# A change to a kernel

A Trainium2 kernel in Tile for eight cores. Each change is traced through the code before it is run; then its result is given, and at the end why.

## The inputs

From the reference program:

~~~python
D_MODEL = 1024
BATCH = 1
SEQ = 1024
DEPTH = 2
N_MIXERS = 2
N_A_LAYERS = (DEPTH + N_MIXERS - 1) // N_MIXERS
N_B_LAYERS = DEPTH // N_MIXERS
SSM_EXPAND = 2
D_INNER = SSM_EXPAND * D_MODEL
HEAD_DIM = 64
N_HEADS = D_INNER // HEAD_DIM
N_GROUPS = 4
HEADS_PER_GROUP = N_HEADS // N_GROUPS
D_STATE = 128
SSM_CONV = 4
CONV_DIM = D_INNER + 2 * N_GROUPS * D_STATE
D_IN_PROJ = 2 * D_INNER + 2 * N_GROUPS * D_STATE + N_HEADS
CHUNK = 128
DT_MIN = 0.001
DT_MAX = 0.1
CONV_KERNEL = 31
D_FF = -(-8 * D_MODEL // (3 * 256)) * 256
EPS = 1e-5
kernel_name = "hybrid_ssd_conformer_trunk"
_drawn_inputs = setup_float32
def setup_float32(seed: int = 0) -> dict:
    key = jax.random.key(0)
    ks = iter(jax.random.split(key, 40))
    def nrm(shape, scale):
        return jax.random.normal(next(ks), shape, jnp.float32) * scale
    na, nb = N_A_LAYERS, N_B_LAYERS
    x = nrm((BATCH, SEQ, D_MODEL), 1.0)
    u = jax.random.uniform(next(ks), (na, N_HEADS), jnp.float32)
    dt0 = jnp.exp(u * (math.log(DT_MAX) - math.log(DT_MIN)) + math.log(DT_MIN))
    dt0 = jnp.maximum(dt0, 1e-4)
    ssm_dt_bias = dt0 + jnp.log(-jnp.expm1(-dt0))
    ssm_a_log = jnp.log(jax.random.uniform(next(ks), (na, N_HEADS), jnp.float32, 1.0, 16.0))
    return {
        "x": x,
        "ssm_norm": 1.0 + nrm((na, D_MODEL), 0.05),
        "ssm_w_in": nrm((na, D_MODEL, D_IN_PROJ), D_MODEL ** -0.5),
        "ssm_conv_w": nrm((na, SSM_CONV, CONV_DIM), SSM_CONV ** -0.5),
        "ssm_conv_b": nrm((na, CONV_DIM), 0.02),
        "ssm_dt_bias": ssm_dt_bias,
        "ssm_a_log": ssm_a_log,
        "ssm_d": 1.0 + nrm((na, N_HEADS), 0.1),
        "ssm_gate_norm": 1.0 + nrm((na, D_INNER), 0.05),
        "ssm_w_out": nrm((na, D_INNER, D_MODEL), D_INNER ** -0.5),
        "cv_norm": 1.0 + nrm((nb, D_MODEL), 0.05),
        "cv_w_pw1": nrm((nb, D_MODEL, 2 * D_MODEL), D_MODEL ** -0.5),
        "cv_b_pw1": nrm((nb, 2 * D_MODEL), 0.02),
        "cv_dw_w": nrm((nb, CONV_KERNEL, D_MODEL), CONV_KERNEL ** -0.5),
        "cv_dw_b": nrm((nb, D_MODEL), 0.02),
        "cv_ln_g": 1.0 + nrm((nb, D_MODEL), 0.05),
        "cv_ln_b": nrm((nb, D_MODEL), 0.02),
        "cv_w_pw2": nrm((nb, D_MODEL, D_MODEL), D_MODEL ** -0.5),
        "cv_b_pw2": nrm((nb, D_MODEL), 0.02),
        "ffn_norm": 1.0 + nrm((DEPTH, D_MODEL), 0.05),
        "ffn_w_gate": nrm((DEPTH, D_MODEL, D_FF), D_MODEL ** -0.5),
        "ffn_w_up": nrm((DEPTH, D_MODEL, D_FF), D_MODEL ** -0.5),
        "ffn_w_down": nrm((DEPTH, D_FF, D_MODEL), D_FF ** -0.5),
        "final_norm": 1.0 + nrm((D_MODEL,), 0.05),
    }
def setup_float32(seed=0):
    import zlib
    import numpy as np
    out = dict(_drawn_inputs(seed))
    spreads = {}
    factors = {'cv_norm': 2.73, 'cv_b_pw1': 6.642, 'cv_dw_b': 11.923, 'cv_ln_b': 7.398, 'cv_b_pw2': 4.492}
    for name, (base, spread) in spreads.items():
        noise = np.random.default_rng([zlib.crc32(name.encode()), seed]).standard_normal(out[name].shape)
        drawn = base * np.exp(spread * noise) if base else spread * noise
        out[name] = __import__('jax').numpy.asarray(drawn.astype(out[name].dtype))
    for name, factor in factors.items():
        out[name] = (out[name] * factor).astype(out[name].dtype)
    return out
def setup_inputs():
    return {k: jnp.asarray(v).astype(jnp.bfloat16) for k, v in setup_float32(0).items()}
~~~

## The kernel

This version passes the check below. Lines that stand in the diff are not repeated here, as marked.

~~~python
from concourse import mybir
import concourse.bass as bass
BF = mybir.dt.bfloat16
F32 = mybir.dt.float32
AF = mybir.ActivationFunctionType
# ... lines 6 to 12 stand in the diff
        "cv_dw_b": (None, ALL8),
        "ssm_gate_norm": (None, ALL8),
        "ssm_dt_bias": (None, ALL8),
        "ssm_a_log": (None, ALL8),
        "ssm_d": (None, ALL8),
    }
def kernel(tc, ins, outs):
    nc = tc.nc
    out = outs[0]
    V, S, T, G = nc.vector, nc.scalar, nc.tensor, nc.gpsimd
    pid = nc.sync.partition_id()
    grp = pid // 2
    from contextlib import ExitStack
    with ExitStack() as st:
        const = st.enter_context(tc.sbuf_pool(name="const", bufs=1))
        wring = st.enter_context(tc.sbuf_pool(name="wring", bufs=RING))
        main = st.enter_context(tc.sbuf_pool(name="main", bufs=1))
        ident = const.tile([128, 128], BF, name="ident")
# ... lines 31 to 53 stand in the diff
        ps_cm = tc.sbuf_pool(name="psub", bufs=1)
# ... lines 55 to 73 stand in the diff
        prow(32, 8, ins["cv_ln_g"][0, :].rearrange("(k p) -> k p", p=128))
        prow(40, 8, ins["cv_ln_b"][0, :].rearrange("(k p) -> k p", p=128))
        prow(48, 16, ins["cv_b_pw1"][0, :].rearrange("(k p) -> k p", p=128))
        prow(64, 31, ins["cv_dw_w"][0, :, :])
        prow(95, 1, ins["cv_dw_b"][:, :])
        prow(96, 2, ins["ssm_gate_norm"][0, :].rearrange("(k p) -> k p", p=128))
        cb, cw = ins["ssm_conv_b"], ins["ssm_conv_w"]
        nc.sync.dma_start(out=pv[98:100, :], in_=cb[0, bass.ds(pid * 256, 256)].rearrange("(k p) -> k p", p=128))
        nc.sync.dma_start(out=pv[100:101, :], in_=cb[:, bass.ds(grp * 128 + 2048, 128)])
        nc.sync.dma_start(out=pv[101:102, :], in_=cb[:, bass.ds(grp * 128 + 2560, 128)])
        nc.sync.dma_start(out=pv[102:106, :], in_=cw[0, :, bass.ds(pid * 256, 128)])
# ... lines 85 to 97 stand in the diff
        for i in range(4):
            specs.append((("wo", i), ins["ssm_w_out"][0, i * 512:(i + 1) * 512, :].rearrange("(k p) c -> p k c", p=128), (4, 1024)))
        def ffn_specs(l):
            for c in range(6):
                n = 512 if c < 5 else 256
                for nm, src in (("g", "ffn_w_gate"), ("u", "ffn_w_up")):
                    specs.append(((nm, l, c), ins[src][l, :, c * 512:c * 512 + n].rearrange("(k p) c -> p k c", p=128), (8, n)))
                specs.append((("d", l, c), ins["ffn_w_down"][l, c * 512:c * 512 + n, :].rearrange("(k p) c -> p k c", p=128), (n // 128, 1024)))
        ffn_specs(0)
        for i in range(4):
            specs.append((("p1", i), None, (8, 512)))
        for i in range(2):
            specs.append((("p2", i), ins["cv_w_pw2"][0, i * 512:(i + 1) * 512, :].rearrange("(k p) c -> p k c", p=128), (4, 1024)))
        ffn_specs(1)
        W = {}
        nxt = [0]
        def pump():
            if nxt[0] >= len(specs):
                return
            key, ap, shp = specs[nxt[0]]
            nxt[0] += 1
            t = wring.tile([128, shp[0], shp[1]], BF, name="wt", tag="wt")
            if key[0] == "p1":
                i = key[1]
                for hh in range(2):
                    nc.sync.dma_start(out=t[:, :, hh * 256:(hh + 1) * 256],
                                      in_=ins["cv_w_pw1"][0, :, hh * 1024 + i * 256: hh * 1024 + (i + 1) * 256].rearrange("(k p) c -> p k c", p=128))
            else:
                nc.sync.dma_start(out=t[:], in_=ap)
            W[key] = t
        for _ in range(RING):
            pump()
        pvp = ps1.tile([128, 128], BF, name="pvp", tag="tp")
# ... lines 131 to 166 stand in the diff
            p = ps1.tile([128, 512], F32, name="ip", tag="ip")
# ... lines 168 to 192 stand in the diff
        T.matmul(csp[:, 1, :], ones[:], af, start=True, stop=True)
        cst = pa.tile([128, 2, 32], F32, name="cst")
        V.tensor_copy(out=cst[:], in_=csp[:])
        dec = pa.tile([128, 2, 32], F32, name="dec")
        V.tensor_tensor(dec[:, 0, :], cst[:, 1, :], cst[:, 0, :], OP.subtract)
        V.tensor_copy(out=dec[:, 1, :], in_=cst[:, 1, :])
# ... lines 199 to 290 stand in the diff
                p = pg.tile([128, 512], F32, name="pg_t", tag="g" if g % 2 else "u")
# ... lines 292 to 330 stand in the diff
                put = pg.tile([128, 4, 128], F32, name="put", tag="u")
                for nm, p in (("g", pgt), ("u", put)):
                    for j in range(nb):
# ... lines 334 to 357 stand in the diff
            pa_t = pg.tile([128, 2, 128], F32, name="pa_t", tag="g")
            pg_t = pg.tile([128, 2, 128], F32, name="pg_t", tag="u")
            for p, off in ((pg_t, 256), (pa_t, 0)):
                for j in range(2):
# ... lines 362 to 417 stand in the diff
~~~

## The check

Each version is built for the chip and then run in the instruction-level simulator with its race detector on. The run must end, and the outputs must be finite and agree with the reference within bounds. A version can fail by a data race, a semaphore race, a deadlock, NaN or inf, wrong values, a read of memory that it has not written, or a refusal by the build. The simulator fills memory that was never written with NaN and refuses most reads of bytes that still belong to an earlier tile. Tile gives a tile its slot at its first write; tiles of one tag take their slots in the order in which the code first writes them, while other ready work may be reordered; a deadlock over slots is found when the kernel is built.

## Change 1, to the kernel above

~~~diff
--- before.py
+++ after.py
@@ -6,7 +6,7 @@
 OP = mybir.AluOpType
 ALL8 = ("core_a", "core_b", "hbm")
 EPS = 1e-5
-RING = 14
+RING = 13
 def input_shard_spec():
     return {
         "cv_dw_w": (None, None, ALL8),
@@ -31,23 +31,32 @@
         ones = const.tile([128, 128], BF, name="ones")
         umask = const.tile([128, 128], BF, name="umask")
         G.memset(ones[:], 1.0)
+        onesf = const.tile([128, 128], F32, name="onesf")
+        G.memset(onesf[:], 1.0)
+        mones = const.tile([128, 128], BF, name="mones")
+        G.memset(mones[:], -1.0)
         mhalf = const.tile([128, 128], F32, name="mhalf")
         G.memset(mhalf[:], -0.5)
         def rsq(dst, src, n):
             G.tensor_scalar(dst, src, 1.0 / n, EPS, OP.mult, OP.add)
             G.tensor_tensor(dst, dst, mhalf[:, :dst.shape[1]], OP.pow)
         G.affine_select(out=ident[:], in_=ones[:], pattern=[[-1, 128]], compare_op=OP.is_equal, fill=0.0, base=0, channel_multiplier=1)
+        identf = const.tile([128, 128], F32, name="identf")
+        G.affine_select(out=identf[:], in_=onesf[:], pattern=[[-1, 128]], compare_op=OP.is_equal, fill=0.0, base=0, channel_multiplier=1)
         G.affine_select(out=umask[:], in_=ones[:], pattern=[[1, 128]], compare_op=OP.is_ge, fill=0.0, base=0, channel_multiplier=-1)
+        mneg = const.tile([128, 4, 128], BF, name="mneg")
+        G.memset(mneg[:], 0.0)
+        G.affine_select(out=mneg[:], in_=mneg[:], pattern=[[0, 4], [1, 128]], compare_op=OP.is_ge, fill=-30000.0, base=0, channel_multiplier=-1)
         a2a_f = main.tile([128, 8, 129], F32, name="a2a_f")
         cin = main.tile([128, 32 + 1024], BF, name="cin")
-        cT = main.tile([128, 8, 128], BF, name="cT")
-        cc_cm = tc.collective(replica_groups=[list(range(8))], shared_outs=[a2a_f[:], cin[:, 32:], cT[:]], sems=3)
+        cT_f = main.tile([128, 8, 70], F32, name="cT_f")
+        cc_cm = tc.collective(replica_groups=[list(range(8))], shared_outs=[a2a_f[:], cin[:, 32:], cT_f[:]], sems=3)
         cc = cc_cm.__enter__()
         x = ins["x"]
         pv = const.tile([128, 128], BF, name="pv")
         V.memset(pv[:], 0.0)
         def prow(row, n, ap):
-            nc.scalar.dma_start(out=pv[row:row + n, :], in_=ap)
+            G.dma_start(out=pv[row:row + n, :], in_=ap)
         wing = ins["ssm_w_in"]
         pa_cm = ExitStack()
         pa = pa_cm.enter_context(tc.sbuf_pool(name="pa", bufs=1))
@@ -55,19 +64,17 @@
         psub = ps_cm.__enter__()
         ps1 = pa_cm.enter_context(tc.psum_pool(name="ps1", bufs=2))
         xts = []
-        for t in range(8):
+        win = psub.tile([128, 8, 772], BF, name="win")
+        def lx(t, eng):
             xt = psub.tile([128, 1024], BF, name="xt", bufs=8)
-            nc.sync.dma_start(out=xt[:], in_=x[0, t * 128:(t + 1) * 128, :])
+            eng.dma_start(out=xt[:], in_=x[0, t * 128:(t + 1) * 128, :])
             xts.append(xt)
-        win = psub.tile([128, 8, 772], BF, name="win")
         def lw(lo, n, src0):
             nc.sync.dma_start(out=win[:, :, lo:lo + n],
                               in_=wing[0, :, bass.ds(src0, n)].rearrange("(k p) c -> p k c", p=128))
-        lw(768, 4, pid * 4 + 5120)
-        lw(512, 128, grp * 128 + 4096)
-        lw(640, 128, grp * 128 + 4608)
-        lw(256, 256, pid * 256 + 2048)
-        lw(0, 256, pid * 256)
+        for t in range(4):
+            lx(t, nc.sync if t % 2 == 0 else nc.scalar)
+        small = const.tile([128, 3, 4], BF, name="small")
         prow(0, 8, ins["ssm_norm"][0, :].rearrange("(k p) -> k p", p=128))
         prow(8, 16, ins["ffn_norm"][:, :].rearrange("l (k p) -> (l k) p", p=128))
         prow(24, 8, ins["cv_norm"][0, :].rearrange("(k p) -> k p", p=128))
@@ -85,13 +92,19 @@
         nc.sync.dma_start(out=pv[106:110, :], in_=cw[0, :, bass.ds(pid * 256 + 128, 128)])
         nc.sync.dma_start(out=pv[110:114, :], in_=cw[0, :, bass.ds(grp * 128 + 2048, 128)])
         nc.sync.dma_start(out=pv[114:118, :], in_=cw[0, :, bass.ds(grp * 128 + 2560, 128)])
-        small = const.tile([128, 3, 4], BF, name="small")
+        lw(256, 256, pid * 256 + 2048)
+        for t in range(4, 8):
+            lx(t, nc.sync if t % 2 == 0 else nc.scalar)
+        lw(512, 128, grp * 128 + 4096)
+        lw(640, 128, grp * 128 + 4608)
+        lw(768, 4, pid * 4 + 5120)
+        lw(0, 256, pid * 256)
         for i, nm in enumerate(("ssm_dt_bias", "ssm_a_log", "ssm_d")):
-            nc.scalar.dma_start(out=small[:, i, :], in_=ins[nm][0:1, :].partition_broadcast(128) if False else ins[nm][0, :].partition_broadcast(128))
+            G.dma_start(out=small[:, i, :], in_=ins[nm][0, :].partition_broadcast(128))
         gfin = const.tile([128, 1024], BF, name="gfin")
-        nc.scalar.dma_start(out=gfin[:], in_=ins["final_norm"][:].partition_broadcast(128))
-        bpw2 = const.tile([128, 1024], BF, name="bpw2")
-        nc.scalar.dma_start(out=bpw2[:], in_=ins["cv_b_pw2"][0, :].partition_broadcast(128))
+        G.dma_start(out=gfin[:], in_=ins["final_norm"][:].partition_broadcast(128))
+        bpw2 = const.tile([1, 1024], BF, name="bpw2")
+        G.dma_start(out=bpw2[:], in_=ins["cv_b_pw2"][:, :])
         xown = main.tile([128, 1024], BF, name="xown")
         nc.sync.dma_start(out=xown[:], in_=x[0, bass.ds(pid * 128, 128), :])
         specs = []
@@ -131,36 +144,43 @@
         T.transpose(pvp[:], pv[:], ident[:])
         prm = const.tile([128, 128], F32, name="prm")
         V.tensor_copy(out=prm[:], in_=pvp[:])
+        prb = const.tile([128, 128], BF, name="prb")
+        V.tensor_copy(out=prb[:], in_=pvp[:])
+        Dch = pa.tile([128, 2], F32, name="Dch")
+        V.tensor_copy(out=Dch[0:64, :], in_=small[0:64, 2, 0::2])
+        V.tensor_copy(out=Dch[64:128, :], in_=small[64:128, 2, 1::2])
+        def bc(ap, n):
+            return ap.unsqueeze(2).broadcast_to([ap.shape[0], ap.shape[1], n])
+        def bcm(ap, n):
+            return ap.unsqueeze(1).broadcast_to([ap.shape[0], n, ap.shape[1]])
+        xT = psub.tile([128, 8, 1024], BF, name="xT")
+        r8 = pa.tile([128, 8], F32, name="r8")
+        rbc = psub.tile([128, 1024], F32, name="rbc")
         diag = psub.tile([128, 4, 4, 128], BF, name="diag")
-        for b in range(4):
-            for j in range(4):
-                G.tensor_scalar(diag[:, b, j, :], ident[:], prm[:, 102 + 4 * b + j:103 + 4 * b + j], None, OP.mult)
-        for k in range(8):
-            G.tensor_scalar(win[:, k, :], win[:, k, :], prm[:, k:k + 1], None, OP.mult)
-        xT = psub.tile([128, 8, 1024], BF, name="xT")
-        for t in range(8):
-            junk = psub.tile([128, 1024], BF, name="junk", bufs=2)
-            ss = pa.tile([128, 1], F32, name="ss", bufs=2)
-            S.activation(junk[:], xts[t][:], AF.Square, accum_out=ss[:])
-            rr = pa.tile([128, 1], F32, name="rr", bufs=2)
-            rsq(rr[:], ss[:], 1024)
-            V.tensor_scalar(xts[t][:], xts[t][:], rr[:], None, OP.mult)
-            tp = ps1.tile([128, 8, 128], BF, name="tp", tag="tp")
-            for k in range(8):
-                T.transpose(tp[:, k, :], xts[t][:, k * 128:(k + 1) * 128], ident[:])
-            if t % 2:
-                S.copy(xT[:, :, t * 128:(t + 1) * 128], tp[:])
-            else:
-                V.tensor_copy(out=xT[:, :, t * 128:(t + 1) * 128], in_=tp[:])
-        dtp = ps1.tile([128, 8, 4], F32, name="dtp", tag="sm", bufs=1)
-        for t in range(8):
-            for k in range(8):
-                T.matmul(dtp[:, t, :], xT[:, k, t * 128:(t + 1) * 128], win[:, k, 768:772], start=(k == 0), stop=(k == 7))
-        dt = pa.tile([128, 8, 4], F32, name="dt")
-        V.tensor_tensor(dt[:], dtp[:], small[:, 0, :].unsqueeze(1).broadcast_to([128, 8, 4]), OP.add)
-        S.activation(dt[:], dt[:], AF.Softplus)
+        dD = pa.tile([128, 2, 128], BF, name="dD")
         raw = psub.tile([128, 4, 1028], BF, name="raw")
         V.memset(raw[:, :, 0:4], 0.0)
+        for hf in range(2):
+            rp = ps1.tile([128, 512], F32, name="rp", tag="sm", bufs=1)
+            for t in range(4 * hf, 4 * hf + 4):
+                tp = ps1.tile([128, 8, 128], BF, name="tp", tag="tp")
+                for k in range(8):
+                    T.transpose(tp[:, k, :], xts[t][:, k * 128:(k + 1) * 128], ident[:])
+                V.tensor_tensor(xT[:, :, t * 128:(t + 1) * 128], tp[:], bc(prb[:, 0:8], 128), OP.mult)
+                junk = psub.tile([128, 1024], BF, name="junk", bufs=2)
+                ss = pa.tile([128, 1], F32, name="ss", bufs=2)
+                S.activation(junk[:], xts[t][:], AF.Square, accum_out=ss[:])
+                rsq(r8[:, t:t + 1], ss[:], 1024)
+                dr = psub.tile([128, 128], F32, name="dr", bufs=2)
+                G.tensor_tensor(dr[:], identf[:], r8[:, t:t + 1].broadcast_to([128, 128]), OP.mult)
+                T.matmul(rp[:, (t % 4) * 128:(t % 4 + 1) * 128], onesf[:], dr[:], start=True, stop=True)
+            S.copy(rbc[:, hf * 512:(hf + 1) * 512], rp[:])
+            if hf == 0:
+                for b in range(4):
+                    for j in range(4):
+                        V.tensor_scalar(diag[:, b, j, :], ident[:], prm[:, 102 + 4 * b + j:103 + 4 * b + j], None, OP.mult)
+                for b in range(2):
+                    V.tensor_scalar(dD[:, b, :], ident[:], Dch[:, b:b + 1], None, OP.mult)
         act = pa.tile([128, 4, 1024], BF, name="act")
         zs = pa.tile([128, 2, 1024], BF, name="zs")
         def inproj(col, hf):
@@ -168,25 +188,44 @@
             for k in range(8):
                 T.matmul(p[:], win[:, k, col:col + 128], xT[:, k, hf * 512:(hf + 1) * 512], start=(k == 0), stop=(k == 7))
             return p
-        for b, col in ((2, 512), (3, 640), (0, 256), (1, 384)):
-            for hf in range(2):
-                p = inproj(col, hf)
-                V.tensor_copy(out=raw[:, b, 4 + hf * 512:4 + (hf + 1) * 512], in_=p[:])
-            for hf in range(2):
-                p = ps1.tile([128, 512], F32, name="ip", tag="ip")
-                for j in range(4):
-                    o = 1 + j + hf * 512
-                    T.matmul(p[:], diag[:, b, j, :], raw[:, b, o:o + 512], start=(j == 0), stop=(j == 3))
-                S.activation(act[:, b, hf * 512:(hf + 1) * 512], p[:], AF.Silu, bias=prm[:, 98 + b:99 + b])
-        for b in range(2):
-            for hf in range(2):
-                p = inproj(b * 128, hf)
-                S.activation(zs[:, b, hf * 512:(hf + 1) * 512], p[:], AF.Silu)
+        def proj_conv(b, hf):
+            p = inproj((256, 384, 512, 640)[b], hf)
+            V.tensor_tensor(raw[:, b, 4 + hf * 512:4 + (hf + 1) * 512], p[:], rbc[:, hf * 512:(hf + 1) * 512], OP.mult)
+        def conv(b, hf):
+            p = ps1.tile([128, 512], F32, name="ip", tag="ip")
+            for j in range(4):
+                o = 1 + j + hf * 512
+                T.matmul(p[:], diag[:, b, j, :], raw[:, b, o:o + 512], start=(j == 0), stop=(j == 3))
+            S.activation(act[:, b, hf * 512:(hf + 1) * 512], p[:], AF.Silu, bias=prm[:, 98 + b:99 + b])
+        def zproj(b, hf):
+            p = inproj(b * 128, hf)
+            zr = psub.tile([128, 512], BF, name="zr", bufs=2)
+            V.tensor_tensor(zr[:], p[:], rbc[:, hf * 512:(hf + 1) * 512], OP.mult)
+            S.activation(zs[:, b, hf * 512:(hf + 1) * 512], zr[:], AF.Silu)
+        dt = pa.tile([128, 8, 4], F32, name="dt")
+        order = [(b, hf) for hf in range(2) for b in (0, 1, 2, 3)]
+        proj_conv(*order[0])
+        for i in range(1, 8):
+            proj_conv(*order[i])
+            conv(*order[i - 1])
+            if i == 5:
+                dtp = ps1.tile([128, 8, 4], F32, name="dtp", tag="sm", bufs=1)
+                for t in range(8):
+                    for k in range(8):
+                        T.matmul(dtp[:, t, :], xT[:, k, t * 128:(t + 1) * 128], win[:, k, 768:772], start=(k == 0), stop=(k == 7))
+                V.tensor_tensor(dt[:], dtp[:], bc(r8[:], 4), OP.mult)
+                V.tensor_tensor(dt[:], dt[:], bcm(small[:, 0, :], 8), OP.add)
+                S.activation(dt[:], dt[:], AF.Softplus)
+        zproj(0, 0)
+        conv(*order[7])
+        zproj(1, 0)
+        zproj(0, 1)
+        zproj(1, 1)
         nea = pa.tile([128, 4], F32, name="nea")
         S.activation(nea[:], small[:, 1, :], AF.Exp)
         V.tensor_scalar(nea[:], nea[:], -1.0, None, OP.mult)
         a = pa.tile([128, 8, 4], BF, name="a")
-        V.tensor_tensor(a[:], dt[:], nea[:].unsqueeze(1).broadcast_to([128, 8, 4]), OP.mult)
+        V.tensor_tensor(a[:], dt[:], bcm(nea[:], 8), OP.mult)
         csp = ps1.tile([128, 2, 32], F32, name="csp", tag="sm", bufs=1)
         af = a[:].rearrange("p z h -> p (z h)")
         T.matmul(csp[:, 0, :], umask[:], af, start=True, stop=True)
@@ -199,92 +238,97 @@
         S.activation(dec[:], dec[:], AF.Exp)
         dtd = pa.tile([128, 32], F32, name="dtd")
         V.tensor_tensor(dtd[:], dec[:, 0, :], dt[:].rearrange("p z h -> p (z h)"), OP.mult)
-        Dch = pa.tile([128, 2], F32, name="Dch")
-        V.tensor_copy(out=Dch[0:64, :], in_=small[0:64, 2, 0::2])
-        V.tensor_copy(out=Dch[64:128, :], in_=small[64:128, 2, 1::2])
         ysf = pa.tile([128, 8, 129], F32, name="ysf")
         ysend = ysf[:].bitcast(BF)
-        Sf = pa.tile([128, 256], F32, name="Sf")
         ps_cm.__exit__(None, None, None)
         ch = pa_cm.enter_context(tc.sbuf_pool(name="ch", bufs=2, reuse_waits="tile"))
-        ps2_cm = tc.psum_pool(name="ps2", bufs=1)
-        ps2 = ps2_cm.__enter__()
-        Sb = None
+        ps2 = pa_cm.enter_context(tc.psum_pool(name="ps2", bufs=1))
+        ssp = ps1.tile([128, 8], F32, name="ssp", tag="sm", bufs=1)
+        Sb = Sf = None
+        h4 = lambda ap: ap.rearrange("p (h c) -> p h c", h=4)
         for z in range(8):
             zz = slice(z * 128, (z + 1) * 128)
             hz = slice(z * 4, z * 4 + 4)
+            aU = ch.tile([128, 4, 128], BF, name="aU", bufs=3)
+            G.tensor_tensor(aU[:], bcm(umask[:], 4), bc(a[:, z, :], 128), OP.mult)
             tt = ps1.tile([128, 3, 128], BF, name="tt", tag="tp")
             for i in range(3):
-                T.transpose(tt[:, i, :], act[:, (0, 1, 2)[i], zz], ident[:])
+                T.transpose(tt[:, i, :], act[:, i, zz], ident[:])
             btok = ch.tile([128, 128], BF, name="btok")
             S.copy(btok[:], tt[:, 2, :])
             xv = tt[:, 0:2, :].rearrange("p b (h c) -> p (b h) c", h=2)
+            xd = ch.tile([128, 4, 64], BF, name="xd")
+            V.tensor_tensor(xd[:], xv, bc(dtd[:, hz], 64), OP.mult)
             xdt = ch.tile([128, 4, 64], BF, name="xdt")
-            V.tensor_tensor(xdt[:], xv, dt[:, z, :].unsqueeze(2).broadcast_to([128, 4, 64]), OP.mult)
-            xd = ch.tile([128, 4, 64], BF, name="xd")
-            V.tensor_tensor(xd[:], xv, dtd[:, hz].unsqueeze(2).broadcast_to([128, 4, 64]), OP.mult)
+            for h in range(4):
+                S.activation(xdt[:, h, :], xv[:, h, :], AF.Copy, scale=dt[:, z, h:h + 1])
             cbp = ps2.tile([128, 128], F32, name="cbp", tag="cb")
             T.matmul(cbp[:], act[:, 2, zz], act[:, 3, zz], start=True, stop=True)
-            cbm = ch.tile([128, 128], BF, name="cbm")
-            V.tensor_tensor(cbm[:], cbp[:], umask[:], OP.mult)
-            aU = ch.tile([128, 4, 128], BF, name="aU")
-            G.tensor_tensor(aU[:], umask[:].unsqueeze(1).broadcast_to([128, 4, 128]), a[:, z, :].unsqueeze(2).broadcast_to([128, 4, 128]), OP.mult)
-            csb = ps1.tile([128, 4, 128], F32, name="csb", tag="ip")
-            T.matmul(csb[:], ones[:], aU[:], start=True, stop=True)
-            dif = ch.tile([128, 4, 128], F32, name="dif")
+            cbs = ch.tile([128, 128], BF, name="cbs")
+            S.copy(cbs[:], cbp[:])
+            if z > 0:
+                csb = ps1.tile([128, 4, 128], F32, name="csb", tag="ip")
+                T.matmul(csb[:], ones[:], aU[:], start=True, stop=True)
+                E1 = ch.tile([128, 4, 128], BF, name="E1")
+                S.activation(E1[:], csb[:], AF.Exp)
+                Cx = ch.tile([128, 4, 128], BF, name="Cx")
+                V.tensor_tensor(Cx[:], E1[:], bcm(act[:, 3, zz], 4), OP.mult)
+            dif = ps1.tile([128, 4, 128], F32, name="dif", tag="ip")
+            T.matmul(dif[:], ones[:], aU[:], start=True, stop=False)
+            T.matmul(dif[:], ident[:], mneg[:], start=False, stop=False)
             for h in range(4):
-                V.tensor_scalar(dif[:, h, :], csb[:, h, :], cst[:, 0, z * 4 + h:z * 4 + h + 1], 0.0, OP.subtract, OP.min)
+                T.matmul(dif[:, h, :], aU[:, h, :], mones[:], start=False, stop=(h == 3))
             E2 = ch.tile([128, 4, 128], BF, name="E2")
             S.activation(E2[:], dif[:], AF.Exp)
             MT = ch.tile([128, 4, 128], BF, name="MT")
-            V.tensor_tensor(MT[:], E2[:], cbm[:].unsqueeze(1).broadcast_to([128, 4, 128]), OP.mult)
-            if z > 0:
-                E1 = ch.tile([128, 4, 128], BF, name="E1")
-                S.activation(E1[:], csb[:], AF.Exp)
-                Cx = ch.tile([128, 4, 128], BF, name="Cx")
-                G.tensor_tensor(Cx[:], E1[:], act[:, 3, zz].unsqueeze(1).broadcast_to([128, 4, 128]), OP.mult)
+            V.tensor_tensor(MT[:], E2[:], bcm(cbs[:], 4), OP.mult)
             yp = ps2.tile([128, 2, 128], F32, name="yp", tag="y")
-            for h in range(4):
-                o = yp[(h % 2) * 64:(h % 2) * 64 + 64, h // 2, :]
-                T.matmul(o, xdt[:, h, :], MT[:, h, :], start=True, stop=(z == 0))
-                if z > 0:
-                    T.matmul(o, Sb[:, h * 64:(h + 1) * 64], Cx[:, h, :], start=False, stop=True)
+            for b in range(2):
+                T.matmul(yp[:, b, :], dD[:, b, :], act[:, b, zz], start=True, stop=False)
+                for h in (2 * b, 2 * b + 1):
+                    o = yp[(h % 2) * 64:(h % 2) * 64 + 64, b, :]
+                    T.matmul(o, xdt[:, h, :], MT[:, h, :], start=False, stop=(z == 0))
+                    if z > 0:
+                        T.matmul(o, Sb[:, h * 64:(h + 1) * 64], Cx[:, h, :], start=False, stop=True)
             if z < 7:
                 stp = ps2.tile([128, 256], F32, name="stp", tag="st")
                 T.matmul(stp[:], btok[:], xd[:].rearrange("p h c -> p (h c)"), start=True, stop=True)
+                Sn = ch.tile([128, 256], F32, name="Sn")
                 if z == 0:
-                    V.tensor_copy(out=Sf[:], in_=stp[:])
+                    V.tensor_copy(out=Sn[:], in_=stp[:])
                 else:
-                    V.tensor_tensor(Sf[:].rearrange("p (h c) -> p h c", h=4), Sf[:].rearrange("p (h c) -> p h c", h=4),
-                                    dec[:, 1, hz].unsqueeze(2).broadcast_to([128, 4, 64]), OP.mult)
-                    V.tensor_tensor(Sf[:], Sf[:], stp[:], OP.add)
+                    V.tensor_tensor(Sn[:], S1[:], stp[:], OP.add)
                 Sb = ch.tile([128, 256], BF, name="Sb")
-                G.tensor_copy(out=Sb[:], in_=Sf[:])
+                G.tensor_copy(out=Sb[:], in_=Sn[:])
+                if z < 6:
+                    S1 = ch.tile([128, 256], F32, name="S1")
+                    hn = slice(z * 4 + 4, z * 4 + 8)
+                    G.tensor_tensor(h4(S1[:]), h4(Sn[:]), bc(dec[:, 1, hn], 64), OP.mult)
             yg = ch.tile([128, 2, 128], BF, name="yg")
-            for b in range(2):
-                V.scalar_tensor_tensor(yg[:, b, :], act[:, b, zz], Dch[:, b:b + 1], yp[:, b, :], OP.mult, OP.add)
-            V.tensor_tensor(yg[:], yg[:], zs[:, :, zz], OP.mult)
+            V.tensor_tensor(yg[:], yp[:], zs[:, :, zz], OP.mult)
             sq = ch.tile([128, 2, 128], BF, name="sq")
-            G.tensor_tensor(sq[:], yg[:], yg[:], OP.mult)
+            V.tensor_tensor(sq[:], yg[:], yg[:], OP.mult)
             for b in range(2):
                 V.tensor_scalar(ysend[:, z, b * 128:(b + 1) * 128], yg[:, b, :], prm[:, 96 + b:97 + b], None, OP.mult)
-            ssp = ps2.tile([128, 1], F32, name="ssp", tag="cb")
-            for b in range(2):
-                T.matmul(ssp[:], sq[:, b, :], ones[:, 0:1], start=(b == 0), stop=(b == 1))
-            V.tensor_copy(out=ysf[:, z, 128:129], in_=ssp[:])
+                T.matmul(ssp[:, z:z + 1], sq[:, b, :], ones[:, 0:1], start=(b == 0), stop=(b == 1))
+        V.tensor_copy(out=ysf[:, :, 128], in_=ssp[:])
         inc = cc.remote_dma_broadcast_einops(a2a_f[:], ysf[:], remote_sem=cc.sems[0], rearrange="R p S f -> S p R f")
         cc.wait_inc(cc.sems[0], inc, acquire=[a2a_f[:]])
         a2a_y = a2a_f[:].bitcast(BF)
-        ps2_cm.__exit__(None, None, None)
         pa_cm.close()
         pb = st.enter_context(tc.sbuf_pool(name="pb", bufs=1))
         tw = st.enter_context(tc.sbuf_pool(name="tw", bufs=2))
         pacc = st.enter_context(tc.psum_pool(name="pacc", bufs=1))
         pg = st.enter_context(tc.psum_pool(name="pg", bufs=2))
-        h = pb.tile([128, 1024], F32, name="h")
+        acc = pacc.tile([128, 2, 512], F32, name="acc")
+        NT = 9
+        dw = pb.tile([128, 31, 128], BF, name="dw")
         gs = pb.tile([128, 4], F32, name="gs")
         V.tensor_reduce(out=gs[:], in_=a2a_f[:, :, 128:129].rearrange("p (g t) o -> p g (t o)", t=2), axis=mybir.AxisListType.X, op=OP.add)
         rsq(gs[:], gs[:], 512)
+        h1 = pb.tile([128, 1024], F32, name="h1")
+        hb = pb.tile([128, 1024], BF, name="hb")
+        lo = pb.tile([128, 1024], BF, name="lo")
         for hf in range(2):
             hs = slice(hf * 512, (hf + 1) * 512)
             for g in range(4):
@@ -292,39 +336,48 @@
                 for k in range(4):
                     kb = 4 * g + k
                     T.matmul(p[:], a2a_y[:, kb // 2, (kb % 2) * 128:(kb % 2) * 128 + 128], W[("wo", g)][:, k, hs], start=(k == 0), stop=(k == 3))
-                V.scalar_tensor_tensor(h[:, hs], p[:], gs[:, g:g + 1], xown[:, hs] if g == 0 else h[:, hs], OP.mult, OP.add)
+                if g == 3:
+                    V.scalar_tensor_tensor(hb[:, hs], p[:], gs[:, g:g + 1], h1[:, hs], OP.mult, OP.add)
+                V.scalar_tensor_tensor(h1[:, hs], p[:], gs[:, g:g + 1], xown[:, hs] if g == 0 else h1[:, hs], OP.mult, OP.add)
         for _ in range(4):
             pump()
-        def rms(dst_dtype=BF):
+        def halfT(hT, i, gcol):
+            tp = pg.tile([128, 4, 128], BF, name="tp2", tag="tp", bufs=1)
+            for k in range(4):
+                T.transpose(tp[:, k, :], hb[:, i * 512 + k * 128:i * 512 + (k + 1) * 128], ident[:])
+            V.tensor_tensor(hT[:, 4 * i:4 * i + 4, :], tp[:], bc(prb[:, gcol + 4 * i:gcol + 4 * i + 4], 128), OP.mult)
+        def stats(src):
             junk = tw.tile([128, 1024], BF, name="junk2")
             ss = tw.tile([128, 2], F32, name="ss2")
             for i in range(2):
-                S.activation(junk[:, i * 512:(i + 1) * 512], h[:, i * 512:(i + 1) * 512], AF.Square, accum_out=ss[:, i:i + 1])
+                S.activation(junk[:, i * 512:(i + 1) * 512], src(i), AF.Square, accum_out=ss[:, i:i + 1])
             rr = tw.tile([128, 1], F32, name="rr2")
-            V.tensor_tensor(rr[:], ss[:, 0:1], ss[:, 1:2], OP.add)
+            G.tensor_tensor(rr[:], ss[:, 0:1], ss[:, 1:2], OP.add)
             rsq(rr[:], rr[:], 1024)
             return rr
-        def normT(gcol):
-            rr = rms()
-            xn = tw.tile([128, 1024], BF, name="xn")
+        def rbcast(rr):
+            dr = tw.tile([128, 128], F32, name="dr2")
+            V.tensor_scalar(dr[:], identf[:], rr[:], None, OP.mult)
+            rp = pg.tile([128, 128], F32, name="rp2", tag="misc", bufs=1)
+            T.matmul(rp[:], onesf[:], dr[:], start=True, stop=True)
+            rb = tw.tile([128, 128], F32, name="rb")
+            V.tensor_copy(out=rb[:], in_=rp[:])
+            return rb
+        accv = lambda i: acc[:, i, :]
+        def ffn(l, src, seed):
             hT = tw.tile([128, 8, 128], BF, name="hT")
             for i in range(2):
-                V.tensor_scalar(xn[:, i * 512:(i + 1) * 512], h[:, i * 512:(i + 1) * 512], rr[:], None, OP.mult)
-                tp = pg.tile([128, 4, 128], BF, name="tp2", tag="tp", bufs=1)
-                for k in range(4):
-                    T.transpose(tp[:, k, :], xn[:, i * 512 + k * 128:i * 512 + (k + 1) * 128], ident[:])
-                V.tensor_tensor(hT[:, 4 * i:4 * i + 4, :], tp[:], prm[:, gcol + 4 * i:gcol + 4 * i + 4].unsqueeze(2).broadcast_to([128, 4, 128]), OP.mult)
-            return hT
-        def ffn(l):
-            hT = normT(8 + 8 * l)
-            acc = [pacc.tile([128, 512], F32, name=f"acc{i}", tag=f"acc{i}") for i in range(2)]
-            pend = None
-            def down(c, hid, nb):
+                halfT(hT, i, 8 + 8 * l)
+            rb = rbcast(stats(src))
+            pend = []
+            def down(items, last):
                 for hf in range(2):
-                    for j in range(nb):
-                        T.matmul(acc[hf][:], hid[:, j, :], W[("d", l, c)][:, j, hf * 512:(hf + 1) * 512],
-                                 start=(c == 0 and j == 0), stop=(c == 5 and j == nb - 1))
-                pump()
+                    for (c, hid, nb) in items:
+                        for j in range(nb):
+                            T.matmul(accv(hf), hid[:, j, :], W[("d", l, c)][:, j, hf * 512:(hf + 1) * 512],
+                                     start=False, stop=(c == 5 and j == nb - 1), skip_group_check=True)
+                for _ in items:
+                    pump()
             for c in range(6):
                 nb = 4 if c < 5 else 2
                 pgt = pg.tile([128, 4, 128], F32, name="pgt", tag="g")
@@ -334,24 +387,38 @@
                         for k in range(8):
                             T.matmul(p[:, j, :], W[(nm, l, c)][:, k, j * 128:(j + 1) * 128], hT[:, k, :], start=(k == 0), stop=(k == 7))
                     pump()
+                gt = tw.tile([128, 4, 128], BF, name="gt")
+                V.tensor_tensor(gt[:, :nb, :], pgt[:, :nb, :], bcm(rb[:], nb), OP.mult)
                 sg = tw.tile([128, 4, 128], BF, name="sg")
-                S.activation(sg[:, :nb, :], pgt[:, :nb, :], AF.Silu)
-                hid = tw.tile([128, 4, 128], BF, name="hid")
-                V.tensor_tensor(hid[:, :nb, :], put[:, :nb, :], sg[:, :nb, :], OP.mult)
-                if pend:
-                    down(*pend)
-                pend = (c, hid, nb)
-            down(*pend)
+                S.activation(sg[:, :nb, :], gt[:, :nb, :], AF.Silu)
+                ut = tw.tile([128, 4, 128], BF, name="ut")
+                V.tensor_tensor(ut[:, :nb, :], put[:, :nb, :], bcm(rb[:], nb), OP.mult)
+                hid = tw.tile([128, 4, 128], BF, name="hid", bufs=3)
+                V.tensor_tensor(hid[:, :nb, :], ut[:, :nb, :], sg[:, :nb, :], OP.mult)
+                if c == 0 and seed:
+                    seed()
+                if 1 <= c <= 4:
+                    down([pend.pop(0)], False)
+                pend.append((c, hid, nb))
+            down(pend, True)
+        def seed0():
+            V.tensor_tensor(lo[:], h1[:], hb[:], OP.subtract)
             for hf in range(2):
                 hs = slice(hf * 512, (hf + 1) * 512)
-                V.tensor_tensor(h[:, hs], h[:, hs], acc[hf][:], OP.add)
-        ffn(0)
-        dw = pb.tile([128, 31, 128], BF, name="dw")
-        for j in range(31):
-            G.tensor_scalar(dw[:, j, :], ident[:], prm[:, 64 + j:65 + j], None, OP.mult)
-        G.memset(cin[:, 0:32], 0.0)
-        hT = normT(24)
-        G.tensor_tensor(h[:], h[:], bpw2[:], OP.add)
+                T.matmul(accv(hf), ident[:], hb[:, hs], start=True, stop=False, skip_group_check=True)
+                T.matmul(accv(hf), ident[:], lo[:, hs], start=False, stop=False, skip_group_check=True)
+            for j in range(NT, 31):
+                S.activation(dw[:, j, :], ident[:], AF.Copy, scale=prm[:, 64 + j:65 + j])
+            G.memset(cin[:, 0:32], 0.0)
+        ffn(0, lambda i: h1[:, i * 512:(i + 1) * 512], seed0)
+        def take():
+            S.copy(hb[:, 0:512], accv(0))
+            V.tensor_copy(out=hb[:, 512:1024], in_=accv(1))
+        take()
+        hT = tw.tile([128, 8, 128], BF, name="hT")
+        for i in range(2):
+            halfT(hT, i, 24)
+        rb = rbcast(stats(accv))
         glu = pb.tile([128, 8, 128], BF, name="glu")
         for i in range(4):
             w = W[("p1", i)]
@@ -362,56 +429,74 @@
                     for k in range(8):
                         T.matmul(p[:, j, :], w[:, k, off + j * 128:off + (j + 1) * 128], hT[:, k, :], start=(k == 0), stop=(k == 7))
             pump()
+            gt = tw.tile([128, 2, 128], F32, name="gtp")
+            V.tensor_tensor(gt[:], pg_t[:], bcm(rb[:], 2), OP.mult)
+            at = tw.tile([128, 2, 128], F32, name="atp")
+            V.tensor_tensor(at[:], pa_t[:], bcm(rb[:], 2), OP.mult)
             sg = tw.tile([128, 2, 128], BF, name="sgp")
             for j in range(2):
                 b = 2 * i + j
-                S.activation(sg[:, j, :], pg_t[:, j, :], AF.Sigmoid, bias=prm[:, 56 + b:57 + b])
-                V.scalar_tensor_tensor(glu[:, b, :], pa_t[:, j, :], prm[:, 48 + b:49 + b], sg[:, j, :], OP.add, OP.mult)
+                S.activation(sg[:, j, :], gt[:, j, :], AF.Sigmoid, bias=prm[:, 56 + b:57 + b])
+                V.scalar_tensor_tensor(glu[:, b, :], at[:, j, :], prm[:, 48 + b:49 + b], sg[:, j, :], OP.add, OP.mult)
         inc = cc.remote_dma_broadcast_einops(cin[:, 32:].rearrange("p (r f) -> p r f", r=8), glu[:], remote_sem=cc.sems[1], rearrange="R p S f -> S p R f")
         cc.wait_inc(cc.sems[1], inc, acquire=[cin[:, 32:]])
-        cv = pb.tile([128, 8, 128], BF, name="cv")
         for hf in range(2):
-            p = pg.tile([128, 512], F32, name="pcv", tag="g")
-            for j in range(31):
-                o = 2 + j + hf * 512
-                T.matmul(p[:], dw[:, j, :], cin[:, o:o + 512], start=(j == 0), stop=(j == 30))
-            S.activation(cv[:, 4 * hf:4 * hf + 4, :], p[:].rearrange("p (a b) -> p a b", a=4), AF.Identity, bias=prm[:, 95:96])
-        inc = cc.remote_dma_broadcast_einops(cT[:], cv[:], remote_sem=cc.sems[2], rearrange="R p S f -> S p R f")
-        cc.wait_inc(cc.sems[2], inc, acquire=[cT[:]])
-        mp = pg.tile([128, 128], F32, name="mp", tag="g")
-        for k in range(8):
-            T.matmul(mp[:], ones[:], cT[:, k, :], start=(k == 0), stop=(k == 7))
-        mu = tw.tile([128, 128], F32, name="mu")
-        V.tensor_scalar(mu[:], mp[:], 1.0 / 1024, None, OP.mult)
-        xc = pb.tile([128, 8, 128], BF, name="xc")
-        V.tensor_tensor(xc[:], cT[:], mu[:].unsqueeze(1).broadcast_to([128, 8, 128]), OP.subtract)
-        sq2 = pb.tile([128, 8, 128], BF, name="sq2")
-        S.activation(sq2[:], xc[:], AF.Square)
-        vp = pg.tile([128, 128], F32, name="vp", tag="u")
-        for k in range(8):
-            T.matmul(vp[:], ones[:], sq2[:, k, :], start=(k == 0), stop=(k == 7))
-        rs = tw.tile([128, 128], F32, name="rs")
-        V.tensor_scalar(rs[:], vp[:], 1.0 / 1024, EPS, OP.mult, OP.add)
-        G.tensor_tensor(rs[:], rs[:], mhalf[:], OP.pow)
-        V.tensor_tensor(xc[:], xc[:], rs[:].unsqueeze(1).broadcast_to([128, 8, 128]), OP.mult)
+            T.matmul(accv(hf), ones[0:1, :], bpw2[0:1, hf * 512:(hf + 1) * 512], start=False, stop=False, skip_group_check=True)
+        cvf = pb.tile([128, 8, 70], F32, name="cvf")
+        cvb = cvf[:].bitcast(BF)
+        dva = pb.tile([128, 2, 512], F32, name="dva")
+        dvb = pb.tile([128, 2, 512], BF, name="dvb")
+        for hf in range(2):
+            base = 2 + hf * 512
+            V.tensor_scalar(dva[:, hf, :], cin[:, base:base + 512], prm[:, 64:65], prm[:, 95:96], OP.mult, OP.add)
+            for j in range(1, NT):
+                V.scalar_tensor_tensor((dvb if j == NT - 1 else dva)[:, hf, :], cin[:, base + j:base + j + 512], prm[:, 64 + j:65 + j], dva[:, hf, :], OP.mult, OP.add)
+        for hf in range(2):
+            p = pg.tile([128, 4, 128], F32, name="pcv", tag="g")
+            base = 2 + hf * 512
+            for tb in range(4):
+                for j in range(NT, 31):
+                    o = base + tb * 128 + j
+                    T.matmul(p[:, tb, :], cin[:, o:o + 128], dw[:, j, :], start=(tb == 0 and j == NT), stop=False)
+            for tb in range(4):
+                T.matmul(p[:, tb, :], dvb[:, hf, tb * 128:(tb + 1) * 128], ident[:], start=False, stop=(tb == 3))
+            S.copy(cvb[:, 4 * hf:4 * hf + 4, 0:128], p[:])
+            for tb in range(4):
+                V.bn_stats(out=cvf[:, 4 * hf + tb, 64:70], in_=p[:, tb, :])
+        inc = cc.remote_dma_broadcast_einops(cT_f[:], cvf[:], remote_sem=cc.sems[2], rearrange="R p S f -> S p R f")
+        cc.wait_inc(cc.sems[2], inc, acquire=[cT_f[:]])
+        cc_cm.__exit__(None, None, None)
+        mv = pb.tile([128, 2], F32, name="mv")
+        stt = pb.tile([128, 8, 6], F32, name="stt")
+        V.tensor_copy(out=stt[:], in_=cT_f[:, :, 64:70])
+        V.bn_aggr(out=mv[:], in_=stt[:].rearrange("p a b -> p (a b)"))
+        rs = pb.tile([128, 1], F32, name="rs")
+        rsq(rs[:], mv[:, 1:2], 1)
+        xn = pb.tile([128, 8, 128], BF, name="xn")
         cn = pb.tile([128, 8, 128], BF, name="cn")
-        for k in range(8):
-            S.activation(cn[:, k, :], xc[:, k, :], AF.Silu, bias=prm[:, 40 + k:41 + k], scale=prm[:, 32 + k:33 + k])
+        cTb = cT_f[:].bitcast(BF)
+        for i in range(2):
+            V.tensor_scalar(xn[:, 4 * i:4 * i + 4, :], cTb[:, 4 * i:4 * i + 4, 0:128], mv[:, 0:1], rs[:], OP.subtract, OP.mult)
+            tp = pg.tile([128, 4, 128], BF, name="tp3", tag="u")
+            for k in range(4):
+                T.transpose(tp[:, k, :], xn[:, 4 * i + k, :], ident[:])
+            for k in range(4):
+                kk = 4 * i + k
+                S.activation(cn[:, kk, :], tp[:, k, :], AF.Silu, bias=prm[:, 40 + kk:41 + kk], scale=prm[:, 32 + kk:33 + kk])
         for hf in range(2):
             hs = slice(hf * 512, (hf + 1) * 512)
-            p = pacc.tile([128, 512], F32, name=f"acc{hf}", tag=f"acc{hf}")
             for k in range(8):
-                T.matmul(p[:], cn[:, k, :], W[("p2", k // 4)][:, k % 4, hs], start=(k == 0), stop=(k == 7))
-            V.tensor_tensor(h[:, hs], h[:, hs], p[:], OP.add)
+                T.matmul(accv(hf), cn[:, k, :], W[("p2", k // 4)][:, k % 4, hs], start=False, stop=(k == 7), skip_group_check=True)
         for _ in range(2):
             pump()
-        cc_cm.__exit__(None, None, None)
+        take()
         every = pb.tile([128, 8, 1024], BF, name="every")
         cc = st.enter_context(tc.collective(replica_groups=[list(range(8))], shared_outs=[every[:]], sems=1))
-        ffn(1)
-        rr = rms()
+        ffn(1, accv, None)
+        rr = stats(accv)
         o = pb.tile([128, 1024], BF, name="o")
-        V.scalar_tensor_tensor(o[:], h[:], rr[:], gfin[:], OP.mult, OP.mult)
+        for i in range(2):
+            V.scalar_tensor_tensor(o[:, i * 512:(i + 1) * 512], accv(i), rr[:], gfin[:, i * 512:(i + 1) * 512], OP.mult, OP.mult)
         inc = cc.remote_dma_broadcast_einops(every[:], o[:], remote_sem=cc.sems[0], repeat="R p f -> S p R f")
         cc.wait_inc(cc.sems[0], inc, acquire=[every[:]])
         nc.sync.dma_start(out=out[0, :, :].rearrange("(r p) d -> p r d", p=128), in_=every[:])
~~~

### Trace

1. The diff in order.
   - RING goes 14→13.
   - New const tiles onesf, mones, identf, mneg; cT becomes cT_f [128,8,70] F32.
   - Small loads move to the Pool queue, x loads are split over SP and ACT, and bpw2 becomes [1,1024].
   - RMS is deferred: xT carries gamma, with the rsqrt in r8/rbc applied after projection; rp takes tag "sm".
   - The conv/projection order is interleaved and dtp moves inside it.
   - The scan gets dif in PSUM, D through dD, Sn/S1 states, and ssp in "sm".
   - h lives in acc (two banks), seeded by hb and lo; ffn and rb are reworked.
   - The depthwise conv is split into 9 VectorE taps and 22 PE taps, with bn_stats sent along; `cc_cm.__exit__` comes earlier.

2. SBUF at the psub peak, in bytes per partition.
   - const: 256·3+512+256+512+512+1024+256+32+2048+2048+512+256 = 8736.
   - main: 4128+2112+2240+2048 = 10528.
   - wring: 13·8192 = 106496.
   - pa: 32+32+512+64+8192+4096+128+32+64+256+256+128+4128 = 17920.
   - psub: 16384+12352+16384+4096+4096+8224+4096+1024+2048 = 68704.
   - The total is 212384. The Trainium skill gives about 208 KiB usable, which is 212992, so 608 bytes remain. RING at 14 would not fit; 13 does, narrowly. Later phases (ch about 22 KB, pb plus tw about 75 KB over 125760) are lighter.

3. PSUM banks. First phase: tp 2, ip 2, sm 1, then cb, y, st: 8. Second phase: acc is 4 KiB, so 2; g 2, u 2, tp 1, misc 1: 8. Exactly full, never over. In "sm" the order is rp, rp, dtp, csp, ssp, and each earlier one is drained by a copy or multiply that does not need a later one.

4. Ring of 13. The 46 specs are 4 wo, 18 ffn, 4 p1, 2 p2, 18 ffn. Tiles 13 to 16 follow the four wo reads. In ffn, c=0 reads g0,u0 and pumps twice; c=1 reads g1,u1,d0 and pumps three times; c=5 reads two, and the final down reads d4,d5 and pumps twice: 18 in all. Does a pump wait on something behind it? Tile 19 (g5), pumped after g1, would under strict rotation wait for d0, read by down at c=1, which needs hid0 but not g5. g5 itself is needed at c=5. No cycle. hid has 3 slots: hid5 needs hid2, consumed at c=3.

5. Norm before projection. `T.matmul(rp[...], onesf[:], dr[:]...)` sums diag(r) over partitions, giving r per token in every row; two halves fill rbc. All rp writes use disjoint columns and complete in one matmul each, so `start=True` losing bits costs nothing. dt uses `bc(r8[:], 4)`, shape [128,8,4], token on partitions: correct. prb is written from pvp before xT reads it, and Dch reads small after its DMA in program order.

6. Conv order. conv(b,0) reads raw columns 1..515, written by the memset of 0:4 and hf=0 (4..515). conv(b,1) reaches back to 513, written by proj_conv(b,0). The loop issues conv for order[0..6], and order[7] follows zproj(0,0), so act is complete.

7. Decay. aU[k,h,l] = [l>=k]·a. `ones`ᵀaU gives cs_l; aUᵀ·mones gives −cs_s; identᵀmneg gives −30000 where l<s. Thus dif[s,h,l] = cs_l−cs_s with future entries exponentiated to zero. Can `ident`/`mneg`, ready early, run before the start matmul? It writes the same bytes, so the dependency holds it.

8. yp in one 1 KiB tile. For b=0: dD with start, heads 0 and 1 on partitions 0–63 and 64–127. Then b=1's dD start clears the bank's bits, after b=0 is finished. Could dD b=1, which needs only act, be hoisted ahead of head 0, which waits for MT? Then head 0 would overwrite the D term. Tile tracks dependencies per bank and holds two TensorE instructions of one bank in queue order, so the printed order stands. ssp columns are likewise consecutive start/add pairs.

9. State. z=0: Sn=stp, S1=Sn·dec(1). z=3: Sn=S1+stp, S1=Sn·dec(4). z=6: Sn, Sb made, no S1, none needed. z=7 reads the Sb of z=6. Every name is written before its read. GpSimd touches only SBUF here.

10. Residual. hb is the rounded sum, written before h1's last update; lo = h1−hb. acc gets both through ident, start on the first only, per bank. Later matmuls are start=False; the skill says VectorE and ScalarE accesses leave the bits alone, so reads by take and stats do not disturb accumulation. seed runs at c=0, the first down at c=1. bpw2 enters through a K=1 matmul on ones[0:1], after the stats read in program order; p2 and ffn(1) then add.

11. Split conv. Taps 0..8 go to dva, with bias from prm column 95, offsets 2+j, the last tap into dvb. dw 9..30 are written in seed0 and only those are read. pcv starts once at tb=0, j=9; tb=1..3 find bits cleared over the whole 2 KiB bank and overwrite, then add. Output is [token, channel]; dvbᵀ·ident has the same layout. dvb's bf16 rounding is of the size of the other bf16 steps.

12. Exchange. cvf: bf16 0..127 fill F32 columns 0..63, bn_stats fills 64..69, so all 70 are written before sending. The receiver gets [token, core block, 70]; stt has 48 numbers for bn_aggr. tp3 transposes return channels to partitions for prm 32/40+kk. `cc_cm.__exit__` follows the third wait_inc; cT_f stays allocated in main. Is each semaphore used once? sems 0, 1, 2, then sems[0] of a new collective: yes.

13. Operand legality. VectorE instructions take at most one PSUM tensor: yp with zs, tp with prb, acc with gfin. GpSimd inputs (ss, mv, identf, Sn) are SBUF. Narrow PSUM writes occur only through transposes of even, unit-step runs.

14. Weighing. The riskiest new access is the second `start=True` on yp's bank, closed by program order in the bank, followed by the 608-byte margin. The group checks on `dif` and `pcv`, written without `skip_group_check`, show no fault by the written bits. The forecast is a pass, with some risk left in space and in the group checks.

Verdict before the run: it passes the check (chance of passing: 77 in 100).

### Result

The version passed the check.

## Why change 1 passed

A near version was refused by the build:

~~~text
ValueError: Not enough space for pool "psub" with 67.09375 kb per partition, max_allocated=0 in MemoryType.SB. There was 59.53125 kb per partition left
Pool allocated at kernel.py:81
~~~

From that version to this one:

~~~diff
--- before.py
+++ after.py
@@ -7,5 +7,5 @@
 ALL8 = ("core_a", "core_b", "hbm")
 EPS = 1e-5
-RING = 14
+RING = 13
 def input_shard_spec():
     return {
~~~

The tightest place is SBUF while `psub` is open. The change adds `onesf`, `mones`, `identf`, `mneg`, `prb`, `dD`, `r8`, `rbc`, `dr` and `zr`, and widens `cT` into `cT_f`.

The line that pays for them is `RING = 13`. One slot of tag `wt` is 8·512 bf16, 8192 bytes per partition.

The near version differs only in `RING = 14`. Its message says `psub` needs 67.09375 kb, which is 68704 bytes and equals the sum of its tiles. Only 59.53125 kb, 60960 bytes, were left. It was short by 7744 bytes, so giving back one slot covers that and leaves 448. The rule comes from the message: a pool that does not fit beside the open pools is refused at build.

A shorter ring does not lock: even if, under strict rotation, the pump after g1 must wait for the slot of d0, `down` at c=1 reads d0 without needing that load.

In `pcv` the only start is at `tb == 0 and j == NT`; by the Trainium skill's PSUM page it clears bits over the whole bank, so the other blocks overwrite and then add.

The trace in hindsight. The forecast was right. Step 2 decided it: it found that 14 slots fail and 13 fit. Its margin is false: "so 608 bytes remain". The message gives 60960 + 8192 − 68704 = 448. The psub figure of 68704 is exact; the missing 160 bytes lie in the other pools or the assumed limit, and the printed lines do not show which. Step 14 repeats "the 608-byte margin"; again 448.

Step 8 leaned on Tile keeping TensorE order within the bank of `yp`. The pass shows this build's order gave right values. The doubt in step 14 about group checks on `dif` and `pcv` is settled too: the check accepted both.

To carry over. When a change adds on-chip tiles to a nearly full SBUF, sum the bytes per partition of every pool open at the peak, and check whether the weight ring gives back enough. Then run the shortened ring's reuse against the reads that free each slot.
